# A change to a kernel

A Trainium2 kernel in raw Bass. Each change is traced through the code before it is run; then its result is given, and at the end why.

## The inputs

From the reference program:

~~~python
D_MODEL = 1024
BATCH = 1
SEQ = 512
DEPTH = 2
DEC_BATCH = 1
DEC_SEQ = 32
PAST_LEN = 128
CHUNK = 64
N_PAIRS = DEPTH // 2
EPS = 1e-6
NEG_INF = -1e30
ROPE_THETA = 500000.0
HEAD_DIM = 64
ROT_DIM = HEAD_DIM // 4
Q_BLOCK = 128
POOL_WINDOWS = (2, 4, 8, 16)
POOL_GROUP = D_MODEL // 8
D_A = len(POOL_WINDOWS) * POOL_GROUP
POOL_STATE = max(POOL_WINDOWS) - 1
H_B = D_MODEL // 128
HKV_B = 2
GQA_B = H_B // HKV_B
WINDOW = 128
WIN_CHUNKS = WINDOW // CHUNK
D_B = H_B * HEAD_DIM
D_EVEN_IN = D_A + D_B + 2 * HKV_B * HEAD_DIM
H_C = 4
DK_C = 64
DV_C = 128
GATE_RANK = 16
GATE_NORM = 16.0
D_CQK = H_C * DK_C
D_C = H_C * DV_C
H_D = 4
HD_D = 64
D_D = H_D * 2 * HD_D
D_ODD_IN = 2 * D_CQK + 2 * D_C + GATE_RANK + 3 * D_D
D_FF = 2816
CONV_W = 3
kernel_name = 'hybrid_streaming_encoder_step'
_drawn_inputs = setup_inputs
def setup_inputs(seed: int = 0) -> dict:
    key = jax.random.key(seed)
    ks = iter(list(jax.random.split(key, 32)))
    def nrm(shape, scale):
        return scale * jax.random.normal(next(ks), shape, jnp.float32)
    def gain(shape):
        return 1.0 + 0.05 * jax.random.normal(next(ks), shape, jnp.float32)
    swa_rows = min(WINDOW, PAST_LEN)
    return {
        'x_prompt': nrm((BATCH, SEQ, D_MODEL), 1.0),
        'x_sample': nrm((DEC_BATCH, DEC_SEQ, D_MODEL), 1.0),
        'cache_pool': nrm((N_PAIRS, DEC_BATCH, POOL_STATE, D_A), 1.0),
        'cache_swa_k': nrm((N_PAIRS, DEC_BATCH, swa_rows, HKV_B, HEAD_DIM), 1.0),
        'cache_swa_v': nrm((N_PAIRS, DEC_BATCH, swa_rows, HKV_B, HEAD_DIM), 1.0),
        'state_gla': nrm((N_PAIRS, DEC_BATCH, H_C, DK_C, DV_C), 0.5),
        'cache_diff_k': nrm((N_PAIRS, DEC_BATCH, PAST_LEN, H_D, 2, HD_D), 1.0),
        'cache_diff_v': nrm((N_PAIRS, DEC_BATCH, PAST_LEN, H_D, 2 * HD_D), 1.0),
        'cache_ffn_conv': nrm((DEPTH, DEC_BATCH, CONV_W - 1, D_FF), 1.0),
        'norm_mix_w': gain((DEPTH, D_MODEL)),
        'norm_ffn_w': gain((DEPTH, D_MODEL)),
        'final_norm_w': gain((D_MODEL,)),
        'even_w_in': nrm((N_PAIRS, D_MODEL, D_EVEN_IN), D_MODEL ** -0.5),
        'pool_w': nrm((N_PAIRS, len(POOL_WINDOWS), POOL_GROUP, POOL_GROUP), POOL_GROUP ** -0.5),
        'pool_scale': gain((N_PAIRS, D_A)),
        'swa_sinks': nrm((N_PAIRS, H_B), 1.0),
        'even_w_out': nrm((N_PAIRS, D_A + D_B, D_MODEL), (D_A + D_B) ** -0.5),
        'odd_w_in': nrm((N_PAIRS, D_MODEL, D_ODD_IN), D_MODEL ** -0.5),
        'gla_w_gate2': nrm((N_PAIRS, GATE_RANK, D_CQK), GATE_RANK ** -0.5),
        'gla_b_gate': nrm((N_PAIRS, D_CQK), 0.1),
        'gla_norm_w': gain((N_PAIRS, DV_C)),
        'diff_lambda': nrm((N_PAIRS, 4, HD_D), 0.1),
        'diff_norm_w': gain((N_PAIRS, 2 * HD_D)),
        'odd_w_out': nrm((N_PAIRS, D_C + D_D, D_MODEL), (D_C + D_D) ** -0.5),
        'ffn_w_up': nrm((DEPTH, D_MODEL, 2 * D_FF), D_MODEL ** -0.5),
        'ffn_conv_w': nrm((DEPTH, CONV_W, D_FF), 0.5),
        'ffn_conv_b': nrm((DEPTH, D_FF), 0.02),
        'ffn_w_down': nrm((DEPTH, D_FF, D_MODEL), D_FF ** -0.5),
    }
def setup_inputs(seed=0):
    import zlib
    import numpy as np
    out = dict(_drawn_inputs(seed))
    spreads = {}
    factors = {'swa_sinks': 8.0, 'gla_norm_w': 3.62, 'diff_norm_w': 3.914, 'ffn_conv_b': 3.719}
    for name, (base, spread) in spreads.items():
        noise = np.random.default_rng([zlib.crc32(name.encode()), seed]).standard_normal(out[name].shape)
        drawn = base * np.exp(spread * noise) if base else spread * noise
        out[name] = jnp.asarray(drawn.astype(out[name].dtype))
    for name, factor in factors.items():
        out[name] = (out[name] * factor).astype(out[name].dtype)
    return out
~~~

## The kernel

This version passes the check below. Parts that the changes do not touch are left out, as marked.

~~~python
import math
from contextlib import ExitStack
import concourse.bass as bass
import numpy as np
from concourse import mybir
F32 = mybir.dt.float32
F32R = mybir.dt.float32r
BF16 = mybir.dt.bfloat16
ALU = mybir.AluOpType
ACT = mybir.ActivationFunctionType
AX = mybir.AxisListType
P = 128
D, SEQ, SMP, PAST = 1024, 512, 32, 128
T = SEQ + SMP
HALF = T // 2
ONE, TWO = 304, 240
KC = D // P
FF = 2816
FC = FF // P
CHUNK = 64
EPS = 1e-6
NEG = -1e30
LAMBDA_INIT = 0.8 - 0.6 * math.exp(-0.3 * 1)
POOL_W = (2, 4, 8, 16)
PS = 15
UE = PS + SEQ + PS + SMP
GE = 2 + SEQ + 2 + SMP
CO = SEQ + 2 + SMP
KEYS = SEQ + PAST + SMP
THETA, ROT = 500000.0, 16
EVEN_IN, ODD_IN, OUT, UP, DOWN_PARTS = 10, 25, 8, 2 * FC, 3
DOWN = KC * DOWN_PARTS
DOWN_ORDER = [(0, 0), (0, 1), (1, 0), (1, 1), (0, 2), (1, 2)]
S_EVEN_OUT = EVEN_IN
S_UP = [EVEN_IN + OUT, 0]
S_DOWN = [S_UP[0] + UP, 0]
S_ODD_IN = S_DOWN[0] + DOWN
S_ODD_OUT = S_ODD_IN + ODD_IN
S_UP[1] = S_ODD_OUT + OUT
S_DOWN[1] = S_UP[1] + UP
NSLAB = S_DOWN[1] + DOWN
RING, RAW = 4, 2
PIECE = 512
COLS = {}
_at = 0
for _name, _n in (("ident", 128), ("ones", 128), ("causal", 128), ("norm", 5 * KC), ("conv_w", 2 * FC * 3),
                  ("conv_b", 2 * FC), ("conv_past", 2 * FC * 2), ("pool_scale", 4), ("sinks", 8),
                  ("b_gate", 2), ("gla_norm", 1), ("diff_norm", 1), ("eps", 1), ("inv_count", 64)):
    COLS[_name] = (_at, _at + _n)
    _at += _n
NCONST = _at
ODD_CHUNKS = ["cr"] + ["cq"] * 2 + ["ck"] * 2 + ["cv"] * 4 + ["dv", "dk"] * 4 + ["dq"] * 4
ODD_PROJ = len(ODD_CHUNKS)
V_KW0, V_ALL = 4, 7
T_STATES = [2, 4, 6, 8, 9]
X_ODD = 3 * KC
NEVEN, NODD, NOUT = 5, 4, 23
PARTNER = [(k + 8) % 16 if k < 16 else k for k in range(32)]
EXP_LN_SET = 6
GLA_SLOT0 = 10
VECTOR_LAST, POOL_LAST = [0, 2, 4, 6, 7], [1, 3, 5]
TILES = [(t * P, P if t < 4 else SMP) for t in range(5)]
def build(nc, io):
    ctx = ExitStack()
    with ctx:
        base = 16512
        top = [base]
        def at(name, shape, dt, offset):
            return nc.alloc_sbuf_tensor_at(name, shape, dt, offset=offset)
        def sb(name, shape, dt=F32):
            size = int(np.prod(shape[1:])) * (2 if dt == BF16 else 4)
            size = (size + 31) // 32 * 32
            t = at(name, shape, dt, top[0])
            top[0] += size
            return t
        x = sb("x", [P, KC, T])
        h_at = top[0]
        h_both = sb("h_both", [P, 2, KC, T], F32R)
        h_lo_at = h_at + KC * T * 4
        h_hi, h_lo = h_both[:, 0], h_both[:, 1]
        y_at = top[0]
        y_both = sb("y_both", [P, 2, FC, T], F32R)
        y_lo_at = y_at + FC * T * 4
        y_hi, y_lo = y_both[:, 0], y_both[:, 1]
        w_hi = sb("w_hi", [P, RING, 1024], F32R)
        w_lo = sb("w_lo", [P, RING, 1024], F32R)
        w_raw = sb("w_raw", [P, RAW, 1024])
        sumsq = sb("sumsq", [P, T])
        rstd = sb("rstd", [P, T])
        sq_at = top[0]
        sq = sb("sq", [P, 2, T])
        ffn_at = top[0]
        gate = [sb(f"gate{p}", [P, GE]) for p in range(2)]
        conv = [sb(f"conv{p}", [P, CO]) for p in range(2)]
        consts = sb("consts", [P, NCONST])
        tails = sb("tails", [P, FC, 4])
        mask_q = sb("mask_q", [P, 2, P], BF16)
        mask_k = sb("mask_k", [P, CHUNK], BF16)
        small = sb("small", [P, 2, 24])
        elast = sb("elast", [P, 2, 9])
        lam = sb("lam", [P, 8])
        tick = sb("tick", [1, 1])
        dnorm = sb("dnorm", [P, 1])
        assert top[0] <= nc.sbuf_usable_end, (top[0], nc.sbuf_usable_end)
        def const(name, *shape):
            a, b = COLS[name]
            v = consts[:, a:b]
            if len(shape) == 2:
                v = v.rearrange("p (a b) -> p a b", a=shape[0])
            if len(shape) == 3:
                v = v.rearrange("p (a b c) -> p a b c", a=shape[0], b=shape[1])
            return v
        ident, ones, causal = const("ident"), const("ones"), const("causal")
        norm_w = const("norm", 5, KC)
        conv_w, conv_b, conv_past = const("conv_w", 2, FC, 3), const("conv_b", 2, FC), const("conv_past", 2, FC, 2)
        eps = const("eps")
        def region(prefix, start, end):
            here = [start]
            def take(name, shape):
                t = at(prefix + name, shape, F32, here[0])
                here[0] += (int(np.prod(shape[1:])) * 4 + 31) // 32 * 32
                assert here[0] <= end, name
                return t
            return take
# ... lines 125 to 136 left out
        e_diff = r2("diff", [P, 4, T])
        first_sq = at("first_squares", [P, KC, T], F32, y_lo_at + 12 * T * 4)
        def sums(n):
            return KC * n - (KC - 1) if n else 0
# ... lines 141 to 176 left out
        gate_rest, val_rest = sumsq[:, 0:TWO], sumsq[:, TWO:2 * TWO]
        o_s_in = sb("sample_state", [P, 256])
        o_s_out = o_wg
        psum = ctx.enter_context(nc.psum_tensor("psum", [P, 8, 512], F32))
        def pair(k):
            return psum[:, 2 * k:2 * k + 2, 0:HALF]
        def pieces(k):
            return [(psum[:, 2 * k, 0:HALF], 0, HALF),
                    (psum[:, 2 * k + 1, 0:SEQ - HALF], HALF, SEQ - HALF),
                    (psum[:, 2 * k + 1, SEQ - HALF:HALF], SEQ, SMP)]
        def halves(v):
            return v.rearrange("p (h t) -> p h t", h=2)
        def sem(name):
            return ctx.enter_context(nc.semaphore(name))
# ... lines 191 to 199 left out
        turned, side_mm = sem("turned"), sem("side_mm")
        s_ready, p_turned, o_ready = sem("s_ready"), sem("p_turned"), sem("o_ready")
        att_ready, og_ready = sem("att_ready"), sem("og_ready")
        head_sum = sem("head_sum")
        act, vec = sem("act"), sem("vec")
        sq_ready, rms_ready, h_hi_done = sem("sq_ready"), sem("rms_ready"), sem("h_hi_done")
        evac = sem("evac")
        silu_in, gated = sem("silu_in"), sem("gated")
        gla_hi, gla_lo = sem("gla_hi"), sem("gla_lo")
        v_out = sem("v_out")
        e_ready, pT_out, y_hi_done = sem("e_ready"), sem("pT_out"), sem("y_hi_done")
        gate_l, decays = sem("gate_l"), sem("decays")
        gelu_ready, ffn_hi = sem("gelu_ready"), sem("ffn_hi")
        gate_out, val_out = sem("gate_out"), sem("val_out")
        hsq_ready, hrms_ready = sem("hsq_ready"), sem("hrms_ready")
        setup = sem("setup")
        sum_add, h_ready = sem("sum_add"), sem("h_ready")
        x_upd, x_low = sem("x_upd"), sem("x_low")
        diff_ready = sem("diff_ready")
        y_lo_done = sem("y_lo_done")
        negm, p_norm = sem("negm"), sem("p_norm")
        gate_z, cum_ready, gla_in = sem("gate_z"), sem("cum_ready"), sem("gla_in")
        att_out, st_ready = sem("att_out"), sem("st_ready")
        head_out = sem("head_out")
        og_read, head_y = sem("og_read"), sem("head_y")
        gate_apart, val_apart = sem("gate_apart"), sem("val_apart")
        edge_in, tap_ready = sem("edge_in"), sem("tap_ready")
        conv_ready, y_f, y_ready = sem("conv_ready"), sem("y_f"), sem("y_ready")
        lam_sum, lam_exp = sem("lam_sum"), sem("lam_exp")
        in_cache = sem("in_cache")
        y_out, y_out_pool = sem("y_out"), sem("y_out_pool")
        last_rstd, x_weighed = sem("last_rstd"), sem("x_weighed")
        x_one, sq_one = sem("x_one"), sem("sq_one")
        EU = [(b, c) for b in range(5) for c in range(2)]
        OU = [(b, h) for b in range(5) for h in range(4)]
        EVEN_FILL = {0: 0, 1: 1, 2: 2, 4: 3, 6: 4, 8: 5, 9: 6}
        ODD_FILL = {-1: (0, 8), 0: (1, 2), 1: (1, 2), 2: (1, 1), 3: (1, 3), 4: (1, 3), 5: (1, 3), 6: (1, 3),
                    7: (1, 1), 8: (0, 1), 9: (0, 1)} | {u: (1, 1) for u in range(10, 20)}
        FILL_SIZE = [KC] * 4 + [4] * KC
        fill_at, fill_end, done, item = {}, {}, 0, 0
        for u in range(-1, 20):
            for place in range(2):
# ... lines 242 to 244 left out
                if done == FILL_SIZE[item]:
                    fill_end[u] = item
                    done, item = 0, item + 1
        assert done == 0 and item == 10
        def even_block(b):
            if b == 4:
                return (SEQ, SMP), (SEQ, PAST + SMP), [("cache", P), (4, SMP)]
            lo = max(b - 1, 0)
            return (b * P, P), (lo * P, (b + 1 - lo) * P), [(t, P) for t in range(lo, b + 1)]
        def odd_block(b):
            if b == 4:
                return (SEQ, SMP), (SEQ, PAST + SMP), [("cache", P), (4, SMP)]
            return (b * P, P), (0, (b + 1) * P), [(t, P) for t in range(b + 1)]
        def s_even(u):
            b = u % 2
            return psum[:, 2 * b:2 * b + 2, :].rearrange("p c (h k) -> p (c h) k", h=2)
        class Order:
            def __init__(self, eng, own):
                self.eng, self.own, self.n = eng, own, {}
                self.last = None
            def __call__(self, ins, sem_=None):
                s = self.own if sem_ is None else sem_
                ins.then_inc(s, 1)
                self.n[s.name] = self.n.get(s.name, 0) + 1
                self.last = (s, self.n[s.name])
                return self.n[s.name]
            def wait(self):
                self.eng.wait_ge(*self.last)
        def in_acc(first, n):
            return 1 if first and n == 2 else 2 + n % 2
        def settle(eng):
            eng.wait_ge(in_const, 16)
        block = ctx.enter_context(nc.Block())
        @block.sync
        def _(sp):
            def load(s, r):
                sp.dma_start(w_raw[:, r], io["weights"][s]).then_inc(in_w[r], 16)
            load(0, 0)
            for c in range(KC):
                sp.dma_start(x[:, c], io["x"][:, c]).then_inc(in_x[c], 16)
            load(1, 1)
            for s in range(RAW, RING):
                sp.wait_ge(w_ready, s - RAW + 1)
                load(s, s % RAW)
            with sp.Fori(1, NSLAB // RING) as i:
                for k in range(RING):
                    sp.wait_ge(w_ready, RING * i + (k - RAW + 1))
                    load(RING * i + k, k % RAW)
            for s in range(NSLAB // RING * RING, NSLAB):
                sp.wait_ge(w_ready, s - RAW + 1)
                load(s, s % RAW)
            for n in range(max(len(VECTOR_LAST), len(POOL_LAST))):
                for chunks, done in ((VECTOR_LAST, y_out), (POOL_LAST, y_out_pool)):
                    if n < len(chunks):
                        c = chunks[n]
                        sp.wait_ge(done, n + 1)
# ... lines 301 to 303 left out
        def _(pool):
# ... lines 305 to 323 left out
            for k in range(RING):
                if k == 2:
                    pool.wait_ge(h_ready, KC)
                split(0, k, first=True)
            first_odd = S_ODD_IN // RING
            with pool.Fori(1, first_odd + 1) as i:
# ... lines 330 to 346 left out
        def _(pe):
            def tiles(acc, s, pairs, first, last):
                for n, (kt, xh, xl) in enumerate(pairs):
                    wh = w_hi[:, s % RING, kt * P:(kt + 1) * P]
                    wl = w_lo[:, s % RING, kt * P:(kt + 1) * P]
                    for half in range(2):
                        cols = slice(half * HALF, (half + 1) * HALF)
                        out = psum[:, 2 * acc + half, 0:HALF]
                        pe.matmul(out, wh, xh[:, cols], start=first and n == 0, stop=False)
                        pe.matmul(out, wh, xl[:, cols], start=False, stop=False)
                        ins = pe.matmul(out, wl, xh[:, cols], start=False, stop=last and n == len(pairs) - 1)
                return ins
            def tiles_apart(acc, s, kt, both, first, last):
                wh = w_hi[:, s % RING, kt * P:(kt + 1) * P]
                wl = w_lo[:, s % RING, kt * P:(kt + 1) * P]
                one = psum[:, 2 * acc, 0:ONE]
                two = psum[:, 2 * acc + 1, 0:2 * TWO].rearrange("p (h t) -> p h t", h=2)
                pe.matmul(one, wh, both[:, 0, 0:ONE], start=first, stop=False)
                pe.matmul(one, wh, both[:, 1, 0:ONE], start=False, stop=False)
                pe.matmul(two, wh, both[:, :, ONE:T], start=first, stop=False)
                pe.matmul(one, wl, both[:, 0, 0:ONE], start=False, stop=last)
                return pe.matmul(two[:, 0], wl, both[:, 0, ONE:T], start=False, stop=last)
            def low_rank(acc, s, c):
                wh = w_hi[:, s % RING, c * P:c * P + 48]
                for half in range(2):
                    cols = slice(half * HALF, (half + 1) * HALF)
                    out = psum[0:48, 2 * acc + half, 0:HALF]
                    pe.matmul(out, wh, h_hi[:, c, cols], start=c == 0, stop=False)
                    ins = pe.matmul(out, wh, h_lo[:, c, cols], start=False, stop=c == KC - 1)
                return ins
            def h_tiles(c0, c1):
                return [(c, h_hi[:, c], h_lo[:, c]) for c in range(c0, c1)]
            def total(n, acc):
                pe.wait_ge(sum_add, sums(n + 1))
                for half in range(2):
                    ins = pe.matmul(psum[:, 2 * acc + half, 0:HALF], ones, sumsq[:, half * HALF:(half + 1) * HALF],
                                    start=True, stop=True)
                ins.then_inc(sum_ready, 1)
            def in_projection(n_norm, s0, ev0, chunks, side):
                for n in range(chunks):
                    pe.wait_ge(w_ready, s0 + n + 1)
                    if n >= (2 if n_norm else 3):
                        pe.wait_ge(evac, ev0 + n - 1)
                    ahead = 2 if n_norm and n == 1 else 0
                    if n_norm and n == 0:
                        pe.wait_ge(stacked, 1)
                    for c in range(ahead, KC):
                        if n_norm and n == 0 and c == KC - 2:
                            pe.wait_ge(w_ready, s0 + 2)
                            tiles(in_acc(False, 1), s0 + 1, h_tiles(0, 2), True, False)
                        if n == 0:
                            pe.wait_ge(h_ready, KC * n_norm + c + 1)
                        if n_norm and n == 0:
                            ins = low_rank(in_acc(False, n), s0 + n, c)
                        else:
                            ins = tiles(in_acc(n_norm == 0, n), s0 + n, h_tiles(c, c + 1), c == 0, c == KC - 1)
                        if n_norm == 0 and n == 2 and c == 1:
                            total(n_norm, 0)
                    ins.then_inc(slab_done, 1)
                    if n_norm and n == 0:
                        total(n_norm, 0)
                    side(n)
            def out_chunk(s, m, acc, yh, yl, c0):
                pe.wait_ge(w_ready, s + 1)
                part = [(4 * (m % 2) + c, yh[:, c0 + c], yl[:, c0 + c]) for c in range(4)]
                tiles(acc, s, part, True, True).then_inc(slab_done if m % 2 else mid_done, 1)
            def ffn(layer, n_norm, upd0):
                s0, d0, f0 = S_UP[layer], S_DOWN[layer], FC * layer
                def up(i, k, fresh=False):
                    pe.wait_ge(w_ready, RING * i + (s0 + k + 1))
                    if not fresh:
                        pe.wait_ge(val_out if k % 2 else gate_out, 2 * i + (f0 + k // 2 - 1))
                    for c in range(KC):
                        ins = tiles_apart(k, s0 + k, c, h_both[:, :, c], c == 0, c == KC - 1)
                    ins.then_inc(slab_done, 1)
# ... lines 422 to 428 left out
                total(n_norm, 3)
                up(0, 2, fresh=True)
                pe.wait_ge(rms_ready, n_norm + 1)
                up(0, 3, fresh=True)
                with pe.Fori(1, FC // 2) as i:
                    for k in range(RING):
                        up(i, k)
                def down(i, q):
                    for at_, (half, part) in enumerate(DOWN_ORDER):
                        j, k = 2 * q + half, 2 * DOWN_PARTS * q + at_
                        pe.wait_ge(w_ready, 4 * DOWN_PARTS * i + (d0 + k + 1))
                        lo, hi = 8 * part, min(8 * part + 8, FC)
                        if part == 0:
                            pe.wait_ge(x_upd, 4 * i + (upd0 + j - 1))
                            if j < 2:
                                pe.wait_ge(val_out, f0 + FC - 1)
                        for f in range(lo, hi):
                            if j == 0:
                                pe.wait_ge(y_ready, f0 + f + 1)
                            ins = tiles_apart(half, d0 + k, f - lo, y_both[:, :, f], f == 0, f == FC - 1)
                        ins.then_inc(slab_done, 1)
                with pe.Fori(0, 2) as i:
                    for q in range(2):
                        down(i, q)
            pe.wait_ge(in_const, 16)
            pe.wait_ge(setup, 1)
            def pool_product(g, acc):
                pe.wait_ge(diff_ready, g if g else 4)
                for half in range(2):
                    ins = pe.matmul(psum[:, 2 * acc + half, 0:HALF], e_wpool[:, g],
                                    e_diff[:, g, half * HALF:(half + 1) * HALF], start=True, stop=True)
                ins.then_inc(side_mm, 1)
            def even_side(n):
                if n == 4:
                    pe.wait_ge(evac, 4)
                    pe.wait_ge(rms_ready, 1)
                    for t, (c, w) in enumerate(TILES):
                        ins = pe.transpose(psum[0:w, t // 4, (t % 4) * P:(t % 4 + 1) * P], e_vT[:, c:c + w], ident)
                    ins.then_inc(turned, 1)
                if 6 <= n < 9:
                    g = n - 5
# ... lines 470 to 477 left out
            def even_scores(u):
# ... lines 479 to 485 left out
                S = s_even(u)
                for j in range(2):
                    for g in range(2):
                        rows = slice(64 * g, 64 * g + 64)
                        ins = pe.matmul(S[0:nq, 2 * g + j, 0:nk], e_qT[rows, 2 * c + j, q0:q0 + nq], e_kT[rows, k0:k0 + nk],
                                        start=True, stop=b == 4)
                        if b == 4 and j == 1:
                            ins.then_inc(s_ready, 1)
                    if b < 4:
                        for g in range(2):
                            rows = slice(64 * g, 64 * g + 64)
                            ins = pe.matmul(S[0:nq, 2 * g + j, nk - CHUNK:nk], mask_q[rows, 0], mask_k[rows],
                                            start=False, stop=b == 0)
                            if b > 0:
                                ins = pe.matmul(S[0:nq, 2 * g + j, 0:CHUNK], mask_q[rows, 1], mask_k[rows],
                                                start=False, stop=True)
                            if j == 1:
                                ins.then_inc(s_ready, 1)
            def even_values(u):
                b, c = EU[u]
                (_, nq), _, runs = even_block(b)
                pe.wait_ge(pT_out, u + 1)
                if c == 0 and b >= 2:
                    pe.wait_ge(y_lo_done, 4 + b - 1)
                for kb, (t, kn) in enumerate(runs):
# ... lines 511 to 516 left out
            def out_fill(s_out, m, upd0, ev):
                if m >= 1:
                    pe.wait_ge(x_upd, upd0 + m)
                elif s_out == S_EVEN_OUT:
                    pe.wait_ge(y_lo_done, 4)
                else:
                    pe.wait_ge(evac, ev)
                out_chunk(s_out + m // 2, m, 3, y_hi, y_lo, 0)
# ... lines 525 to 551 left out
            def turn(src, waits):
                for s, v in waits:
                    pe.wait_ge(s, v)
                for t, (c, w) in enumerate(TILES):
                    ins = pe.transpose(psum[0:w, t // 4, (t % 4) * P:(t % 4 + 1) * P], src[:, c:c + w], ident)
                ins.then_inc(turned, 1)
            def odd_side(n):
                if n == 1:
                    pe.wait_ge(in_odd, 16 * NODD)
                    pe.wait_ge(evac, EVEN_IN + 1)
                    for j in range(2):
                        for half in range(2):
                            ins = pe.matmul(psum[:, 2 * j + half, 0:HALF], o_wg[0:48, j * P:(j + 1) * P],
                                            o_cr[0:48, half * HALF:(half + 1) * HALF], start=True, stop=True)
                    ins.then_inc(side_mm, 1)
                if 6 <= n < 10:
# ... lines 568 to 580 left out
                if n >= GLA_SLOT0:
                    k = n - GLA_SLOT0
                    if k % 2 == 0:
                        if k >= 2:
# ... lines 585 to 588 left out
                            for p in range(2):
                                ins = pe.matmul(psum[:, 2 + p, 256:256 + 2 * w], ones, sq_h[:, 2 * w * p:2 * w * (p + 1)],
                                                start=True, stop=True)
                            ins.then_inc(head_sum, 1)
                        if k // 2 < 5:
# ... lines 594 to 598 left out
            def stage_a(t):
# ... lines 600 to 605 left out
                for j in range(2):
                    for p in range(2):
                        pe.matmul(psum[0:w, p, j * w:(j + 1) * w], o_kd[64 * p:64 * p + 64, j, c0:c0 + w],
                                  o_q[64 * p:64 * p + 64, j, c0:c0 + w], start=True, stop=True)
                for cc in range(2 if t < 4 else 1):
                    r = slice(64 * cc, 64 * cc + min(w, 64))
                    for j in range(2):
                        for p in range(2):
                            e = 2 * p + j
                            ins = pe.matmul(psum[64 * p:64 * p + 64, cc, 256 + j * P:256 + (j + 1) * P],
                                            o_kw[r, t, j * P + 64 * p:j * P + 64 * p + 64],
                                            o_cv[r, t, e * P:(e + 1) * P], start=True, stop=True)
                ins.then_inc(att_ready, 1)
            def stage_b(t):
# ... lines 620 to 640 left out
            def odd_scores(u):
# ... lines 642 to 652 left out
                for c in (1, 0):
                    rows = slice(64 * c, 64 * c + 64)
                    S = psum[0:nq, 2 * (u % 2) + c, 0:nk]
# ... lines 656 to 661 left out
            def odd_values(u):
                b, h = OU[u]
                (_, nq), _, runs = odd_block(b)
                pe.wait_ge(pT_out, 10 + u + 1)
                if h == 0 and b >= 1:
                    pe.wait_ge(head_out, b)
                for kb, (t, kn) in enumerate(runs):
                    v = d_vc[0:kn, h * P:(h + 1) * P] if t == "cache" else o_dv[0:kn, t, h * P:(h + 1) * P]
                    ins = pe.matmul(psum[:, 4, h * nq:(h + 1) * nq], v, d_probsT[u % 2][0:kn, kb * nq:(kb + 1) * nq],
                                    start=kb == 0, stop=kb == len(runs) - 1)
                ins.then_inc(o_ready, 1)
            def odd_head_sums(b):
                nq = TILES[b][1]
                pe.wait_ge(hsq_ready, 5 + b + 1)
                pe.matmul(psum[:, 5, 0:4 * nq], ones, sq_h[:, 0:4 * nq], start=True, stop=True).then_inc(head_sum, 1)
            def gate_fill(e, k0, k1):
                s = S_ODD_IN + ODD_PROJ + e
                if k0 == 0:
                    pe.wait_ge(w_ready, s + 1)
                    pe.wait_ge(evac, EVEN_IN + ODD_PROJ + e if e else EVEN_IN + ODD_PROJ - 1)
                ins = tiles(3, s, h_tiles(k0, k1), k0 == 0, k1 == KC)
                if k1 == KC:
                    ins.then_inc(slab_done, 1)
# ... lines 685 to 698 left out
            def odd_fill(u, place):
                item, k0, k1 = fill_at[u, place]
                if item < 4:
                    gate_fill(item, k0, k1)
                else:
                    gla_fill(item - 4, k0, k1)
# ... lines 705 to 707 left out
            for u, (b, h) in enumerate(OU):
# ... lines 709 to 719 left out
                odd_fill(u, 1)
                if h == 1 and b >= 1:
                    odd_head_sums(b - 1)
            odd_values(19)
# ... lines 724 to 731 left out
            pe.wait_ge(sum_add, sums(5) - 1)
            pe.matmul(psum[:, 4, 0:ONE], ones, sumsq[:, 0:ONE], start=True, stop=False)
            pe.matmul(psum[:, 5, 0:TWO], ones, sumsq[:, ONE:T], start=True, stop=False)
            pe.wait_ge(sq_one, 1)
            pe.matmul(psum[:, 4, 0:ONE], ones, sq[:, (KC - 1) % 2, 0:ONE], start=False, stop=True).then_inc(sum_ready, 1)
            pe.wait_ge(sq_ready, KC * 5)
            pe.matmul(psum[:, 5, 0:TWO], ones, sq[:, (KC - 1) % 2, ONE:T], start=False, stop=True).then_inc(sum_ready, 1)
        @block.scalar
        def _(ac):
            o = Order(ac, act)
            loop = [None]
            def square(c, n, i=None):
                if i is not None:
                    settle(ac)
                o(ac.activation(sq[:, c % 2], x[:, c] if i is None else x[:, 4 * i + c], ACT.Square), sq_ready)
            def norm_hi(c, n, i=None):
                ch = c if i is None else 4 * i + c
                if i is not None:
                    settle(ac)
                w = norm_w[:, n, c:c + 1] if i is None else norm_w[:, n, bass.ds(ch, 1)]
                ac.activation(h_hi[:, ch], x[:, ch], ACT.Copy, scale=w).then_inc(h_hi_done, 1)
            def rms(n, acc):
                if n:
                    load_tables(EXP_LN_SET)
                ac.wait_ge(sum_ready, n + 1)
                o(ac.activation(halves(rstd), pair(acc), ACT.Ln, bias=eps, scale=1.0 / D))
                o.wait()
                o(ac.activation(rstd[:, :], rstd[:, :], ACT.Exp, scale=-0.5), rms_ready)
            def load_tables(which):
                nc.scalar.add_instruction(mybir.InstLoadActFuncSet(
                    name=nc.get_next_instruction_name(), engine=mybir.EngineType.Activation,
                    act_func_set_id=which, ins=[], outs=[]))
            def dma(dst, src, s):
                ac.dma_start(dst, src).then_inc(s, 16)
            def ffn(layer, n_norm, upd0):
                s0, d0, f0, g0 = S_UP[layer], S_DOWN[layer], FC * layer, sums(n_norm + 1)
                def high(i, p):
                    ac.wait_ge(y_f, 2 * i + (f0 + p))
                    settle(ac)
                    ac.activation(y_hi[:, 2 * i + (p - 1)], sq[:, 1 - p], ACT.Copy).then_inc(ffn_hi, 1)
# ... lines 772 to 814 left out
                ac.wait_ge(sum_add, g0 + c - 1)
                ac.activation(sq[:, c % 2, 0:ONE], x[:, c, 0:ONE], ACT.Square).then_inc(sq_one, 1)
                ac.wait_ge(x_upd, upd0 + c + 1)
                ac.activation(sq[:, c % 2, ONE:T], x[:, c, ONE:T], ACT.Square).then_inc(sq_ready, 1)
                ac.wait_ge(sum_ready, 5)
                o(ac.activation(rstd[:, 0:ONE], psum[:, 4, 0:ONE], ACT.Ln, bias=eps, scale=1.0 / D))
# ... lines 821 to 826 left out
            def out_norm(n, upd0, early):
                for m in range(KC):
                    ac.wait_ge(x_upd, upd0 + m + 1)
                    if m < early:
                        norm_hi(m, n)
                    ac.wait_ge(sum_add, sums(n) + m - 1)
                    square(m, n)
                for m in range(early, KC):
                    norm_hi(m, n)
            dma(consts[:, :], io["consts"], in_const)
            load_tables(EXP_LN_SET)
            ac.wait_ge(in_const, 16)
            for c in range(KC):
                ac.wait_ge(in_x[c], 16)
                norm_hi(c, 0)
                o(ac.activation(first_sq[:, c], x[:, c], ACT.Square), sq_ready)
            dma(e_u[:, :, PS + SEQ:2 * PS + SEQ], io["pool_past"], in_even)
            dma(e_wpool[:, :, :], io["pool_w"], in_even)
            dma(e_vc[:, :], io["swa_v"], in_even)
            dma(e_rope[:, :, :], io["rope"], in_even)
            dma(e_kT[:, SEQ:SEQ + PAST], io["swa_k"], in_even)
            rms(0, 0)
            def pooled(p, g, acc):
                ac.wait_ge(side_mm, p)
                ac.activation(halves(y_hi[:, g]), pair(acc), ACT.Copy,
                              scale=const("pool_scale")[:, g:g + 1]).then_inc(y_hi_done, 1)
            for n in range(EVEN_IN - 1):
                if n == 4:
                    ac.wait_ge(turned, 1)
                    ac.activation(e_v[:, 0:4], psum[:, 0, :].rearrange("p (t f) -> p t f", t=4), ACT.Copy)
                    ac.activation(e_v[0:SMP, 4], psum[0:SMP, 1, 0:P], ACT.Copy).then_inc(v_out, 1)
# ... lines 858 to 866 left out
            def even_exp(u):
# ... lines 868 to 872 left out
                S = s_even(u)
# ... lines 874 to 880 left out
            def even_turned(u):
                b, _ = EU[u]
                (_, nq), _, runs = even_block(b)
                ac.wait_ge(p_turned, u + 1)
                if u >= 2:
                    ac.wait_ge(o_ready, u - 1)
                for kb, (_, kn) in enumerate(runs):
                    ins = ac.activation(probsT[u % 2][0:kn, kb, 0:4 * nq], psum[0:kn, 2 * (u % 2) + kb, 0:4 * nq],
                                        ACT.Copy)
                ins.then_inc(pT_out, 1)
# ... lines 891 to 918 left out
            def turned_out(dst, h, count):
                ac.wait_ge(turned, count)
                o(ac.activation(dst[:, 0:4, h * P:(h + 1) * P],
                                psum[:, 0, :].rearrange("p (t f) -> p t f", t=4), ACT.Copy))
                ac.activation(dst[0:SMP, 4, h * P:(h + 1) * P], psum[0:SMP, 1, 0:P], ACT.Copy).then_inc(v_out, 1)
            for n in range(ODD_PROJ):
# ... lines 925 to 950 left out
                if n >= GLA_SLOT0:
                    k = n - GLA_SLOT0
                    t = (k - 1) // 2
                    if k % 2 == 1:
# ... lines 955 to 958 left out
                        ac.activation(sq_h[:, 0:4 * w].rearrange("p (c n) -> p c n", c=2), psum[:, 2:4, 0:2 * w],
                                      ACT.Square).then_inc(hsq_ready, 1)
                    elif k >= 2:
                        c0, w = TILES[t]
# ... lines 963 to 966 left out
                        ac.activation(r_g[:, 0:4 * w], r_g[:, 0:4 * w], ACT.Exp, scale=-0.5).then_inc(hrms_ready, 1)
                    if n >= 2 and ODD_CHUNKS[n - 2] == "dv":
                        turned_out(o_dv, t, 6 + t)
                        if t == 3:
# ... lines 971 to 977 left out
            def odd_exp(u):
                b, h = OU[u]
                (_, nq), (_, nk), _ = odd_block(b)
                sm = small[0:nq, u % 2]
                if u >= 2:
                    ac.wait_ge(p_turned, 10 + u - 1)
                ac.wait_ge(negm, 20 + u + 1)
                for c in (1, 0):
                    ac.activation(d_probs[u % 2][0:nq, c, 0:nk], psum[0:nq, 2 * (u % 2) + c, 0:nk],
                                  ACT.Exp, bias=sm[:, 4 + c:5 + c], scale=0.125,
                                  accum_out=sm[:, 8 + c:9 + c]).then_inc(e_ready, 1)
# ... lines 989 to 1001 left out
            def head_squares(b):
                nq = TILES[b][1]
                ac.wait_ge(head_out, b + 1)
                ac.wait_ge(head_sum, 5 + b)
                ac.activation(sq_h[:, 0:4 * nq], head_t[:, 0:4 * nq], ACT.Square).then_inc(hsq_ready, 1)
            def head_rstd(b):
                nq = TILES[b][1]
                ac.wait_ge(head_sum, 5 + b + 1)
                o(ac.activation(r_h[:, 0:4 * nq], psum[:, 5, 0:4 * nq], ACT.Ln, bias=eps, scale=1.0 / P))
                o.wait()
                ac.activation(r_h[:, 0:4 * nq], r_h[:, 0:4 * nq], ACT.Exp, scale=-0.5).then_inc(hrms_ready, 1)
            def head_hi(b):
                q0, nq = TILES[b]
                ac.wait_ge(head_y, 5 + b + 1)
                ac.activation(d_hi[:, :, q0:q0 + nq], head_t[:, 0:4 * nq].rearrange("p (h q) -> p h q", h=4),
                              ACT.Copy).then_inc(y_hi_done, 1)
            def gate_silu(e):
                ac.wait_ge(evac, EVEN_IN + ODD_PROJ + e + 1)
                ac.activation(g_raw[:, e], g_raw[:, e], ACT.Silu).then_inc(silu_in, 1)
                load_tables(EXP_LN_SET)
            def gate_hi(e):
                ac.wait_ge(gated, e + 1)
                ac.activation(y_hi[:, e], o_og[:, e], ACT.Copy).then_inc(gla_hi, 1)
            odd_exp(0)
            odd_exp(1)
            for u, (b, h) in enumerate(OU):
# ... lines 1028 to 1030 left out
                if fill_end.get(u - 2, 4) < 4:
                    gate_hi(fill_end[u - 2])
                if h == 0 and b >= 1:
                    head_squares(b - 1)
                if h == 2 and b >= 1:
                    head_rstd(b - 1)
                if h == 3 and b >= 1:
                    head_hi(b - 1)
                if u + 2 < len(OU):
# ... lines 1040 to 1051 left out
        def _(ve):
            o = Order(ve, vec)
            def clear_sum(n):
                if n:
                    ve.wait_ge(sum_ready, n)
                o(ve.memset(sumsq[:, :], 0.0))
            def add_square(c, n, i=0):
                ve.wait_ge(sq_ready, 4 * i + (KC * n + c + 1))
                ve.tensor_tensor(sumsq[:, :], sumsq[:, :], sq[:, c % 2], ALU.add).then_inc(sum_add, 1)
            def norm_low(c, n, i=None):
                ch = c if i is None else 4 * i + c
                ve.wait_ge(h_hi_done, KC * n + c + 1 if i is None else 4 * i + (KC * n + c + 1))
                if i is not None:
                    settle(ve)
                w = norm_w[:, n, c:c + 1] if i is None else norm_w[:, n, bass.ds(ch, 1)]
                ve.scalar_tensor_tensor(h_lo[:, ch], x[:, ch], w, h_hi[:, ch].bitcast(F32),
                                        ALU.mult, ALU.subtract).then_inc(h_ready, 1)
            def inverse_rms(n):
                ve.wait_ge(rms_ready, n + 1)
            def grouped(dst, acc, gap):
                for src, c, w in pieces(acc):
                    at_ = c + gap + (gap if c >= SEQ else 0)
                    ins = ve.tensor_tensor(dst[:, at_:at_ + w], src, rstd[:, c:c + w], ALU.mult)
                return ins
            def add_out(slab, value, acc, m):
                ve.wait_ge(slab, value)
                ve.tensor_tensor(halves(x[:, m]), halves(x[:, m]), pair(acc), ALU.add).then_inc(x_upd, 1)
            def out_first(s0, m, mid0, upd0):
                if m >= 0:
                    add_out(slab_done if m % 2 else mid_done, (s0 if m % 2 else mid0) + m // 2 + 1, 3, m)
# ... lines 1082 to 1097 left out
            def ffn(layer, n_norm, upd0):
                s0, d0, f0 = S_UP[layer], S_DOWN[layer], FC * layer
                def low(i, p):
                    f = 2 * i + (p - 1)
                    ve.wait_ge(ffn_hi, 2 * i + (f0 + p))
                    settle(ve)
                    ve.tensor_tensor(y_lo[:, f], sq[:, 1 - p], y_hi[:, f].bitcast(F32), ALU.subtract).then_inc(y_ready, 1)
                def fold(acc, rest):
                    two = psum[:, 2 * acc + 1, 0:TWO]
                    ve.tensor_tensor(two, two, rest, ALU.add).then_inc(vec, 1)
                    return two
                def chunk(i, p):
# ... lines 1110 to 1112 left out
                    def tap(j):
                        return conv_w[:, layer, one, j]
                    ve.wait_ge(slab_done, 4 * i + (s0 + 2 * p + 1))
                    if layer or not (isinstance(i, int) and i == 0):
                        ve.wait_ge(conv_ready, 2 * i + (f0 + p - 1))
                    settle(ve)
# ... lines 1119 to 1139 left out
                    ve.wait_ge(slab_done, 4 * i + (s0 + 2 * p + 2))
                    if layer or not (isinstance(i, int) and i == 0):
                        ve.wait_ge(y_ready, 2 * i + (f0 + p - 1))
                    ve.tensor_tensor(sq[:, p, 0:ONE], psum[:, 4 * p + 2, 0:ONE], rstd[:, 0:ONE], ALU.mult)
# ... lines 1144 to 1165 left out
                def down(i, j):
                    ve.wait_ge(slab_done, 12 * i + (d0 + 6 * (j // 2) + 4 + j % 2 + 1))
                    xm, acc = x[:, 4 * i + j], 2 * (j % 2)
                    if n_norm == 3 and 4 * i + j == KC - 1:
                        ve.tensor_tensor(xm[:, 0:ONE], xm[:, 0:ONE], psum[:, acc, 0:ONE], ALU.add).then_inc(x_one, 1)
                        ve.tensor_tensor(xm[:, ONE:T], xm[:, ONE:T], psum[:, acc + 1, 0:TWO], ALU.add).then_inc(x_low, 1)
                    else:
                        ve.tensor_tensor(xm[:, ONE:T], xm[:, ONE:T], psum[:, acc + 1, 0:TWO], ALU.add).then_inc(x_low, 1)
                        ve.tensor_tensor(xm[:, 0:ONE], xm[:, 0:ONE], psum[:, acc, 0:ONE], ALU.add)
                    ve.wait_ge(x_low, 4 * i + (KC * layer + j + 1))
                    settle(ve)
                    ve.tensor_tensor(xm[:, ONE:T], xm[:, ONE:T], psum[:, acc + 1, TWO:2 * TWO],
                                     ALU.add).then_inc(x_upd, 1)
                    if n_norm < 3:
                        norm_low(j, n_norm + 1, i)
                    if n_norm < 3 or 4 * i + j < KC - 1:
                        ve.wait_ge(sum_add, 4 * i + (sums(n_norm + 1) + j))
                        add_square(j, n_norm + 1, i)
                if n_norm < 3:
                    with ve.Fori(0, 2) as i:
                        for j in range(4):
                            down(i, j)
                else:
                    for m in range(KC):
                        down(m // 4, m % 4)
            o(ve.memset(mask_q[:, :, :], 0.0))
            o(ve.memset(mask_k[:, :], 0.0))
            o.wait()
            for r in (0, 64):
                o(ve.memset(mask_q[r:r + 1, 0, 0:CHUNK], 1.0))
                o(ve.memset(mask_q[r:r + 1, 1, CHUNK:P], 1.0))
                o(ve.memset(mask_k[r:r + 1, :], NEG))
            o(ve.memset(e_u[:, :, 0:PS], 0.0))
            ve.nop().then_inc(setup, 1)
            for c in range(KC):
                norm_low(c, 0)
            ve.wait_ge(sq_ready, KC)
            o(ve.tensor_tensor(first_sq[:, 0:4], first_sq[:, 0:4], first_sq[:, 4:8], ALU.add))
            o.wait()
            o(ve.tensor_tensor(first_sq[:, 0:2], first_sq[:, 0:2], first_sq[:, 2:4], ALU.add))
            o.wait()
            ve.tensor_tensor(sumsq[:, :], first_sq[:, 0], first_sq[:, 1], ALU.add).then_inc(sum_add, 1)
            inverse_rms(0)
            def scale_rope(rope):
                for k in range(2):
                    o(ve.tensor_tensor(rope[:, k], rope[:, k], rstd[:, :], ALU.mult))
# ... lines 1212 to 1245 left out
            def pooled_low(p, g, acc):
                ve.wait_ge(y_hi_done, p)
                o(ve.scalar_tensor_tensor(halves(y_lo[:, g]), pair(acc), const("pool_scale")[:, g:g + 1],
                                          halves(y_hi[:, g]).bitcast(F32), ALU.mult, ALU.subtract), y_lo_done)
            for n in range(EVEN_IN):
                acc = in_acc(True, n)
                ve.wait_ge(slab_done, n + 1)
                if n < 3 or n == 9:
# ... lines 1254 to 1297 left out
            def even_low(b):
                (q0, nq), _, _ = even_block(b)
                ve.wait_ge(y_hi_done, 4 + b + 1)
                o(ve.tensor_tensor(h_lo[:, 4:8, q0:q0 + nq], psum[:, 4 + b % 2, 0:4 * nq].rearrange("p (j q) -> p j q", j=4),
                                   h_hi[:, 4:8, q0:q0 + nq].bitcast(F32), ALU.subtract), y_lo_done)
# ... lines 1303 to 1306 left out
            for u, (b, c) in enumerate(EU):
                if u + 1 < len(EU):
                    even_normalise(u + 1)
                if u in EVEN_FILL:
                    out_first(S_EVEN_OUT, EVEN_FILL[u], 0, 0)
                if c == 0 and b >= 1:
                    even_low(b - 1)
                if u + 2 < len(EU):
# ... lines 1315 to 1435 left out
            def odd_max(u):
                b, h = OU[u]
                (_, nq), (_, nk), _ = odd_block(b)
                sm = small[0:nq, u % 2]
                ve.wait_ge(s_ready, 20 + 2 * u + 2)
                o(ve.tensor_reduce(sm[:, 0:2], psum[0:nq, 2 * (u % 2):2 * (u % 2) + 2, 0:nk], AX.X, ALU.max))
                o.wait()
                o(ve.tensor_scalar(sm[:, 4:6], sm[:, 0:2], -0.125, None, ALU.mult), negm)
            def odd_normalise(u):
                b, h = OU[u]
                (_, nq), (_, nk), _ = odd_block(b)
                sm = small[0:nq, u % 2]
                p0, p1 = d_probs[u % 2][0:nq, 0, 0:nk], d_probs[u % 2][0:nq, 1, 0:nk]
                ve.wait_ge(e_ready, 20 + 2 * u + 2)
                o(ve.reciprocal(sm[:, 20:22], sm[:, 8:10]))
                o.wait()
                o(ve.tensor_scalar(p1, p1, sm[:, 21:22], lam[0:nq, 5:6], ALU.mult, ALU.mult))
                o.wait()
                o(ve.scalar_tensor_tensor(p0, p0, sm[:, 20:21], p1, ALU.mult, ALU.subtract), p_norm)
            def head_copy(b):
                nq = TILES[b][1]
                ve.wait_ge(o_ready, 10 + 4 * b + 4)
                if b:
                    ve.wait_ge(y_lo_done, 9 + b)
                o(ve.tensor_copy(head_t[:, 0:4 * nq], psum[:, 4, 0:4 * nq]), head_out)
            def head_scale(b):
                nq = TILES[b][1]
                ve.wait_ge(hrms_ready, 5 + b + 1)
                o(ve.scalar_tensor_tensor(head_t[:, 0:4 * nq], head_t[:, 0:4 * nq], dnorm[:, :], r_h[:, 0:4 * nq],
                                          ALU.mult, ALU.mult), head_y)
            def head_low(b):
                q0, nq = TILES[b]
                ve.wait_ge(y_hi_done, 9 + b + 1)
                o(ve.tensor_tensor(d_lo[:, :, q0:q0 + nq], head_t[:, 0:4 * nq].rearrange("p (h q) -> p h q", h=4),
                                   d_hi[:, :, q0:q0 + nq].bitcast(F32), ALU.subtract), y_lo_done)
            def gate_in(e):
                ve.wait_ge(slab_done, S_ODD_IN + ODD_PROJ + e + 1)
                o(ve.tensor_tensor(halves(g_raw[:, e]), pair(3), halves(rstd), ALU.mult), evac)
            def gate_mix(e):
                ve.wait_ge(silu_in, e + 1)
                o(ve.tensor_tensor(o_og[:, e], o_og[:, e], g_raw[:, e], ALU.mult), gated)
            def gate_low(e):
                ve.wait_ge(gla_hi, e + 1)
                o(ve.tensor_tensor(y_lo[:, e], o_og[:, e], y_hi[:, e].bitcast(F32), ALU.subtract), gla_lo)
# ... lines 1480 to 1518 left out
_INS = {"x": (P, KC, T), "weights": (NSLAB, P, 1024), "consts": (P, NCONST), "pool_w": (P, 4, P),
        "swa_v": (P, P), "rope": (P, 2, T), "swa_k": (P, P), "pool_past": (P, 4, PS), "gate_w": (48, 256),
        "lambda": (P, 256), "state": (P, 256), "diff_k": (P, 4, P), "diff_v": (P, 512)}
_OUTS = {"y": (P, KC * T), "pool_new": (P, 4, 2, PS), "swa_v_new": (2, P, P), "swa_k_new": (P, 2, P),
# ... lines 1523 to 1529 left out
    def columns(m):
        return m.reshape(m.shape[0] // P, P, m.shape[1] // P, P).transpose(2, 1, 0, 3)
# ... lines 1532 to 1534 left out
    def out_slabs(m, s):
        for half in range(2):
            t = m[512 * half:512 * (half + 1)].reshape(4, P, 4, 2, P)
            w[s + 4 * half:s + 4 * half + 4] = t.transpose(2, 1, 3, 0, 4).reshape(4, P, KC, P)
# ... lines 1539 to 1563 left out
    def put(name, v):
        c[:, COLS[name][0]:COLS[name][1]] = v
    def chunked(v):
        return v.reshape(-1, P).T
# ... lines 1568 to 1614 left out
    def g(n):
        s = slice(0, SEQ) if n == 0 else slice(SEQ, T)
        return (pool[n], k[n], v[n], st[n], dk[s][None, None], dv[s][None, None], ffn[n])
    return tuple(np.ascontiguousarray(a) for a in (y[None, 0:SEQ], y[None, SEQ:T], *g(0), *g(1)))
def kernel(**inputs):
    import concourse.bacc as bacc
    from concourse.bass_utils import run_bass_kernel_spmd
    nc = bacc.Bacc("TRN2", target_bir_lowering=False, num_devices=1)
    arrays = lay_out(inputs)
    io = {n: nc.dram_tensor(f"in_{n}", s, F32, kind="ExternalInput").ap() for n, s in _INS.items()}
    io |= {n: nc.dram_tensor(f"out_{n}", s, F32, kind="ExternalOutput").ap() for n, s in _OUTS.items()}
    build(nc, io)
    r = run_bass_kernel_spmd(nc, [{f"in_{n}": arrays[n] for n in _INS}], core_ids=[0])
    return take_out({n: r.results[0][f"out_{n}"] for n in _OUTS})
~~~

## The check

Each version is built for the chip and then run in the instruction-level simulator with its race detector on. The run must end, and the outputs must be finite and agree with the reference within bounds. A version can fail by a data race, a semaphore race, a deadlock, NaN or inf, wrong values, a read of memory that it has not written, or a refusal by the build. The simulator fills memory that was never written with NaN and refuses most reads of bytes that still belong to an earlier tile. The race detector takes semaphore waits and drains, with what follows from them, as order. Queue order serves between TensorE's matmuls and transposes, except in the row-tile case below; on another engine it does not order a compute instruction's write after an earlier compute instruction's read, whatever the distance. It also counts as data races, when nothing orders them, two engines on one PSUM bank and 32-partition quadrant, reads included; two matmuls from different row tiles of one tiling mode into one bank and quadrant; and two Pool instructions in which different Q7 cores both read or both write the same 16 partitions, the cores being counted from each operand's start partition. A wait on an engine's compute instruction covers its earlier compute instructions. Most reads of SBUF or PSUM bytes last written under another tensor's name are refused, padding included.

## Change 1, to the kernel above

~~~diff
--- before.py
+++ after.py
@@ -40,6 +40,7 @@
 S_DOWN[1] = S_UP[1] + UP
 NSLAB = S_DOWN[1] + DOWN
 RING, RAW = 4, 2
+WARM = 52
 PIECE = 512
 COLS = {}
 _at = 0
@@ -100,6 +101,7 @@
         elast = sb("elast", [P, 2, 9])
         lam = sb("lam", [P, 8])
         tick = sb("tick", [1, 1])
+        zeros = sb("zeros", [P, 2 * P], BF16)
         dnorm = sb("dnorm", [P, 1])
         assert top[0] <= nc.sbuf_usable_end, (top[0], nc.sbuf_usable_end)
         def const(name, *shape):
@@ -212,7 +214,7 @@
         gelu_ready, ffn_hi = sem("gelu_ready"), sem("ffn_hi")
         gate_out, val_out = sem("gate_out"), sem("val_out")
         hsq_ready, hrms_ready = sem("hsq_ready"), sem("hrms_ready")
-        setup = sem("setup")
+        setup, zeroed = sem("setup"), sem("zeroed")
         sum_add, h_ready = sem("sum_add"), sem("h_ready")
         x_upd, x_low = sem("x_upd"), sem("x_low")
         diff_ready = sem("diff_ready")
@@ -281,8 +283,9 @@
                 sp.dma_start(w_raw[:, r], io["weights"][s]).then_inc(in_w[r], 16)
             load(0, 0)
             for c in range(KC):
+                if c == 2:
+                    load(1, 1)
                 sp.dma_start(x[:, c], io["x"][:, c]).then_inc(in_x[c], 16)
-            load(1, 1)
             for s in range(RAW, RING):
                 sp.wait_ge(w_ready, s - RAW + 1)
                 load(s, s % RAW)
@@ -400,7 +403,7 @@
                             ins = low_rank(in_acc(False, n), s0 + n, c)
                         else:
                             ins = tiles(in_acc(n_norm == 0, n), s0 + n, h_tiles(c, c + 1), c == 0, c == KC - 1)
-                        if n_norm == 0 and n == 2 and c == 1:
+                        if n_norm == 0 and n == 2 and c == 2:
                             total(n_norm, 0)
                     ins.then_inc(slab_done, 1)
                     if n_norm and n == 0:
@@ -450,6 +453,9 @@
                 with pe.Fori(0, 2) as i:
                     for q in range(2):
                         down(i, q)
+            pe.wait_ge(zeroed, 1)
+            for _ in range(WARM):
+                pe.matmul(psum[:, 7, 0:2 * P], zeros[:, 0:P], zeros[:, :], start=True, stop=True)
             pe.wait_ge(in_const, 16)
             pe.wait_ge(setup, 1)
             def pool_product(g, acc):
@@ -839,6 +845,10 @@
             for c in range(KC):
                 ac.wait_ge(in_x[c], 16)
                 norm_hi(c, 0)
+                if c == 1:
+                    for k in range(2):
+                        o(ac.activation(first_sq[:, k], x[:, k], ACT.Square), sq_ready)
+            for c in range(2, KC):
                 o(ac.activation(first_sq[:, c], x[:, c], ACT.Square), sq_ready)
             dma(e_u[:, :, PS + SEQ:2 * PS + SEQ], io["pool_past"], in_even)
             dma(e_wpool[:, :, :], io["pool_w"], in_even)
@@ -1188,6 +1198,7 @@
                 else:
                     for m in range(KC):
                         down(m // 4, m % 4)
+            ve.memset(zeros[:, :], 0.0).then_inc(zeroed, 1)
             o(ve.memset(mask_q[:, :, :], 0.0))
             o(ve.memset(mask_k[:, :], 0.0))
             o.wait()
~~~

### Trace

1. Hunks in order.
 - `WARM = 52`: a Python constant.
 - `zeros = sb("zeros", [P, 2 * P], BF16)`: 512 bytes per partition, placed between `tick` and `dnorm`.
 - `zeroed = sem("zeroed")`: one more semaphore.
 - SP: `load(1, 1)` moves from after all eight x loads to before `x[:, 2]`; it touches `w_raw[:, 1]` and `in_w[1]`.
 - PE: `total(0, 0)` inside chunk n=2 moves from after c=1 to after c=2; banks 0 and 1, `sum_add`, `sum_ready`.
 - PE: a wait on `zeroed`, then 52 matmuls into bank 7, columns 0 to 255.
 - ACT: `first_sq` squares for k=0,1 come after norm_hi(1), the other six after norm_hi(7); `sq_ready`, `h_hi_done`.
 - DVE: `ve.memset(zeros[:, :], 0.0).then_inc(zeroed, 1)` ahead of the mask memsets.

2. Space, since SBUF looks almost full. In bytes per partition from 16512: x 17408 gives 33920; h_both 34816 gives 68736; y_both 95744 gives 164480; w_hi and w_lo 32768 give 197248; w_raw 8192 gives 205440; sumsq and rstd 4352 give 209792; sq 4352 gives 214144. Each gate is 548*4 = 2192, padded to 2208, and each conv 2184, padded to 2208; the four give 222976. NCONST is 384+40+132+44+88+4+8+2+1+1+1+64 = 769, so consts is 3076 padded to 3104: 226080. tails 352, mask_q 512, mask_k 128, small 192, elast 96, lam 32, tick 32: 227424. zeros 512: 227936. dnorm 32: 227968 at the assert. Later `o_s_in = sb("sample_state", [P, 256])` adds 1024: 228992. The Trainium skill gives 224 KiB active per partition, 229376 bytes, with 16 KiB reserved as scratch; the base of 16512 already lies past 16384. So 384 bytes remain if the usable end is the active end. Lines 125 to 136 and 141 to 176, where another `sb` call could stand, are left out; on the printed allocations it fits.

3. Does moving the later tensors disturb an overlay? zeros sits after `tick`, and only dnorm and sample_state shift. The printed overlay starts are `h_at`, `h_lo_at`, `y_at`, `y_lo_at`, `sq_at` and `ffn_at`, all taken earlier and unchanged. `first_sq` starts at `y_lo_at + 12 * T * 4` and spans y_lo chunks 12 to 19 of 22, also unmoved. The shifted tensors keep their own names and sizes.

4. SP order. The queue is now load 0, x0, x1, load 1, x2 to x7, and then `sp.wait_ge(w_ready, s - RAW + 1)` with s=2 (value 1) and s=3 (value 2). `load(1, 1)` is the first use of raw slot 1, so it needs no wait before it. `in_w[1]` receives the same 16 and each `in_x[c]` its own 16. DMA completion order across transfers is not assumed anywhere: ACT waits on `in_x[c]` by index. The later loads that reuse slots 0 and 1 keep their `w_ready` waits. The split body is partly left out, but its input slot and semaphore are unchanged. Nothing is lost here.

5. Who writes zeros before PE reads it? The DVE memset covers all 128 partitions and all 256 bf16 columns, and its increment is attached to the engine instruction itself. PE executes `pe.wait_ge(zeroed, 1)` before the first warm matmul. No printed line writes zeros again, so a write after these reads does not arise. The memset does not go through `o`, so Order's counts on `vec` and the values used by `o.wait()` stay the same. Its inc is the only one on `zeroed`. The access is ordered.

6. Operand legality of the warm matmul: stationary `zeros[:, 0:P]` is 128 by 128, moving is 128 by 256, both bf16 in SBUF; the output is fp32 in PSUM, 256 columns = 1024 bytes, half of one bank. Stationary and moving overlap in SBUF, but both are reads. Memory, widths and dtypes fit the engine's limits: at most 512 output columns and fp32 accumulation. There are 52 complete groups, each with start and stop, so no value accumulates.

7. Can bank 7 be hurt by the warm writes? Accumulator 3 is banks 6 and 7. In the even projection `in_acc(True, n)` gives n=0: 2+0 = 2, n=1: 3, n=2: 1, and n=3: 3. The first real writer of bank 7 is chunk 1, whose c=0 matmul has `start=first and n == 0`, true, on columns 0 to 271 and all 128 partitions. The Trainium skill says that a `first_mm` matmul clears the written bits of the whole bank over its quadrants and overwrites, so the warm zeros cannot leak. Columns 272 and up were never touched by the warm matmuls. All writers are TensorE with the same full 128-row tile, whose order serves in the check. DVE reads acc 3 for chunk 1 only after `ve.wait_ge(slab_done, n + 1)`, value 2, whose producer follows the warm matmuls in PE order. No bank conflict follows.

8. Could PE's new wait close a cycle? It is DVE's first instruction in the printed list, before the masks, and needs nothing from PE. Then DVE goes to `setup`, and PE's old waits on in_const and setup follow. The path is open.

9. The ACT split. Trips: c=0 waits in_x[0], norm_hi(0); c=1 waits in_x[1], norm_hi(1), then squares 0 and 1; c=2 to 7 do norm_hi only; the second loop runs `range(2, KC)` and squares 2 to 7. That is 2+6 = 8 increments of `sq_ready` and 8 of `h_hi_done`. Each square reads x[:, k] already waited for, since norm_hi on the same chunk came after its `in_x` wait. Does the `if c == 1` block use k twice or skip one? The chunks are {0,1} and {2..7}: none twice, none missing.

10. Readers of the squares: DVE does eight `norm_low`, each waiting `h_hi_done` c+1, which norm_hi(c) meets in chunk order still, then `ve.wait_ge(sq_ready, KC)` before the adds over all eight. No printed reader uses an intermediate sq_ready value at this stage. The following DMAs on the ACT queue and `rms(0, 0)` still come after all eight squares in program order, so any overlay they have stands as before relative to these writes.

11. `total(0, 0)` at c=2. It waits `sums(1)` = 8-7 = 1 on sum_add, and writes banks 0 and 1 with start. The open groups of chunk 2 are acc 1, banks 2 and 3, so their written bits are untouched; c=3 continues accumulating. Exactly one call occurs, because c=2 is reached once for n=2 and `n_norm == 0`. Deadlock question: can the sum wait for chunk 2? sum_add needs sq_ready 8 and eight h_hi_done, none of which PE produces. Chunk 2 itself needs w_ready 3, and Pool's k=2 split needs `h_ready` 8, from DVE after ACT; neither needs total. The first evac wait is at n=3 (value 2); it follows total in PE order, so DVE's rms_ready wait can be met first.

12. Banks 0 and 1 next go to the transposes in even_side at n=4, behind `evac` 4 and `rms_ready` 1; ACT's read of pair(0) precedes rms_ready. This closes independently of the c index.

13. Semaphores: one more on top of well under a hundred printed, against the skill's 256; the hidden declarations are nine lines at most.

14. Weighing: no certain fault was found. The riskiest new access is the set of warm matmuls in bank 7, closed by chunk 1's `start` on its first matmul and DVE's `slab_done` wait, with zeros covered by `pe.wait_ge(zeroed, 1)`. What remains is the tight SBUF total, 228992 of 229376, with unseen allocation lines. The forecast is that the version passes.

Verdict before the run: it passes the check (chance of passing: 92 in 100).

### Result

The version passed the check. It also gave the right result on a Trainium2 chip.

## Why change 1 passed

A near version failed with a data race:

~~~text
RaceCondition: Single-core race (core 0)
READ(mask_q_64) without proper synchronization with prior op WRITE(mask_q_64) which is DVE instruction #3, but this READ is only synchronized with DVE instructions through #2.
Prior Instruction I-6523 : DVE Memset wait:S[vec]>=2 out=[dt.bfloat16@mask_q_64_set:[[256, 1], [1, 64]]] mode=Const constant=16256  update:S[vec]++1
Current Instruction I-385 :  PE Matmult wait:S[setup]>=1 out=[dt.float32@psum_set+3584:[[4096, 128], [1, 256]]] in=[dt.bfloat16@mask_q_64_set:[[256, 128], [1, 256]], dt.bfloat16@mask_q_64_set:[[256, 128], [1, 128]]] start_tensor_calc=True stop_tensor_calc=True tile_size=(128, 128) tile_position=(0, 0) 
~~~

From that version to this one:

~~~diff
--- before.py
+++ after.py
@@ -102,4 +102,5 @@
         lam = sb("lam", [P, 8])
         tick = sb("tick", [1, 1])
+        zeros = sb("zeros", [P, 2 * P], BF16)
         dnorm = sb("dnorm", [P, 1])
         assert top[0] <= nc.sbuf_usable_end, (top[0], nc.sbuf_usable_end)
@@ -214,5 +215,5 @@
         gate_out, val_out = sem("gate_out"), sem("val_out")
         hsq_ready, hrms_ready = sem("hsq_ready"), sem("hrms_ready")
-        setup = sem("setup")
+        setup, zeroed = sem("setup"), sem("zeroed")
         sum_add, h_ready = sem("sum_add"), sem("h_ready")
         x_upd, x_low = sem("x_upd"), sem("x_low")
@@ -453,9 +454,9 @@
                     for q in range(2):
                         down(i, q)
+            pe.wait_ge(zeroed, 1)
+            for _ in range(WARM):
+                pe.matmul(psum[:, 7, 0:2 * P], zeros[:, 0:P], zeros[:, :], start=True, stop=True)
+            pe.wait_ge(in_const, 16)
             pe.wait_ge(setup, 1)
-            for _ in range(WARM):
-                pe.matmul(psum[:, 7, 0:2 * P], mask_q[:, 0], mask_q[:, :, :].rearrange("p a b -> p (a b)"),
-                          start=True, stop=True)
-            pe.wait_ge(in_const, 16)
             def pool_product(g, acc):
                 pe.wait_ge(diff_ready, g if g else 4)
@@ -1198,4 +1199,5 @@
                     for m in range(KC):
                         down(m // 4, m % 4)
+            ve.memset(zeros[:, :], 0.0).then_inc(zeroed, 1)
             o(ve.memset(mask_q[:, :, :], 0.0))
             o(ve.memset(mask_k[:, :], 0.0))
~~~

The fragile place is the 52 warm matmuls, which read SBUF almost at once. `ve.memset(zeros[:, :], 0.0).then_inc(zeroed, 1)` puts the increment on the writing instruction, and `pe.wait_ge(zeroed, 1)` stands before the first read.

The near version read `mask_q` after `pe.wait_ge(setup, 1)` alone. `setup` is raised by `ve.nop()`. The Trainium skill's PSUM page says a nop's increment only shows that earlier instructions were dispatched, not finished.

Before the nop, `o.wait()` covers DVE #1 and #2, the two full memsets. The message agrees: the Matmult waited `S[setup]>=1`, yet is "only synchronized with DVE instructions through #2". The racing write I-6523 is #3, a Memset of constant 16256 (1.0 in bf16) waiting `S[vec]>=2`, the first row memset of the loop.

Those row memsets and `setup` remain in the passing kernel. Its printed readers of `mask_q`, in `even_scores`, come after PE's `pe.wait_ge(h_ready, KC * n_norm + c + 1)`. DVE's `norm_low` increments follow the memsets, and a wait on an engine instruction covers earlier ones.

In bank 7, chunk 1's first matmul has `start` true, so it clears the written bits and overwrites the warm zeros before DVE reads behind `slab_done`.

The trace in hindsight. Step 5 decided it: the increment is "attached to the engine instruction itself", which is exactly what the near version lacked; steps 7 and 8 closed bank 7 and the wait order.

Recounted: `sample_state` ends at 228992 and 384 bytes remain to 229376; `sums(1)` is 1; squares are 2+6 = 8.

Step 7's "All writers are TensorE" holds up to chunk 1; later `fold` writes bank `2 * acc + 1` from DVE, with its accumulator in left-out lines.

Steps 2, 4 and 13 rested partly on left-out allocations, `split` and declarations. The pass settles that the space and semaphores suffice and the run ends; the chip result is separate evidence.

To carry over. When matmuls are added before an engine's setup has been otherwise awaited, check that the awaited increment sits on the instruction that writes their operand or on a later compute instruction of that engine; an increment on a trailing nop covers only writes already waited for or drained.
